# A change to a kernel

A Trainium2 kernel in raw Bass. Each change is traced through the code before it is run; then its result is given, and at the end why.

## The inputs

From the reference program:

~~~python
D_MODEL = 1024
BATCH = 1
SEQ = 256
DEPTH = 2
HEAD_DIM = 128
QBLOCK = 128
A_HEADS = 4
A_KV_RANK = 256
IDX_HEADS = 4
IDX_DIM = 64
DSA_TOPK = 256
B_HEADS = 4
CMP_LEN = 32
CMP_STRIDE = 16
SEL_BLOCK = 64
N_SEL = 8
WINDOW = 512
C_HEADS = 8
NUM_BUCKETS = 32
MAX_DISTANCE = 128
D_FF = 2816
N_EXPERTS = 8
TOP_K = 2
EXPERT_FF = 3584
RMS_EPS = 1e-6
NEG_BIG = -1e30
N_EVEN = (DEPTH + 1) // 2
N_ODD = DEPTH // 2
EVEN_SPLITS = (A_HEADS * HEAD_DIM, A_KV_RANK, IDX_HEADS * IDX_DIM, IDX_DIM, IDX_HEADS,
               B_HEADS * HEAD_DIM, 6 * HEAD_DIM, 3 * B_HEADS)
EVEN_IN = sum(EVEN_SPLITS)
MIX_EVEN = (A_HEADS + B_HEADS) * HEAD_DIM
MIX_ODD = C_HEADS * HEAD_DIM
kernel_name = 'hybrid_dsa_nsa_stickbreak_moe'
_drawn_inputs = setup_inputs
def setup_inputs(seed: int = 0) -> dict:
    key = jax.random.key(seed)
    ks = jax.random.split(key, 32)
    f32 = jnp.float32
    def nrm(k, shape, scale):
        return jax.random.normal(k, shape, f32) * scale
    def gain(k, shape):
        return 1.0 + 0.02 * jax.random.normal(k, shape, f32)
    hd = HEAD_DIM
    return {
        'x': nrm(ks[0], (BATCH, SEQ, D_MODEL), 1.0),
        'rel_bias': nrm(ks[1], (NUM_BUCKETS, A_HEADS + B_HEADS), 0.2),
        'ev_norm_mix': gain(ks[2], (N_EVEN, D_MODEL)),
        'ev_w_in': nrm(ks[3], (N_EVEN, D_MODEL, EVEN_IN), D_MODEL ** -0.5),
        'ev_kv_norm': gain(ks[4], (N_EVEN, A_KV_RANK)),
        'ev_w_uk': nrm(ks[5], (N_EVEN, A_KV_RANK, hd), A_KV_RANK ** -0.5),
        'ev_w_uv': nrm(ks[6], (N_EVEN, A_KV_RANK, hd), A_KV_RANK ** -0.5),
        'ev_cmp_pos': nrm(ks[7], (N_EVEN, 2, CMP_LEN, hd), 0.02),
        'ev_cmp_w1': nrm(ks[8], (N_EVEN, 2, CMP_LEN * hd, hd), (CMP_LEN * hd) ** -0.5),
        'ev_cmp_w2': nrm(ks[9], (N_EVEN, 2, hd, hd), hd ** -0.5),
        'ev_w_out': nrm(ks[10], (N_EVEN, MIX_EVEN, D_MODEL), MIX_EVEN ** -0.5),
        'ev_norm_ffn': gain(ks[11], (N_EVEN, D_MODEL)),
        'ev_w_gate': nrm(ks[12], (N_EVEN, D_MODEL, D_FF), D_MODEL ** -0.5),
        'ev_w_up': nrm(ks[13], (N_EVEN, D_MODEL, D_FF), D_MODEL ** -0.5),
        'ev_w_down': nrm(ks[14], (N_EVEN, D_FF, D_MODEL), D_FF ** -0.5),
        'od_norm_mix': gain(ks[15], (N_ODD, D_MODEL)),
        'od_w_qkv': nrm(ks[16], (N_ODD, D_MODEL, 3 * MIX_ODD), D_MODEL ** -0.5),
        'od_w_out': nrm(ks[17], (N_ODD, MIX_ODD, D_MODEL), MIX_ODD ** -0.5),
        'od_norm_ffn': gain(ks[18], (N_ODD, D_MODEL)),
        'od_w_router': nrm(ks[19], (N_ODD, D_MODEL, N_EXPERTS), D_MODEL ** -0.5),
        'od_w_gate': nrm(ks[20], (N_ODD, N_EXPERTS, D_MODEL, EXPERT_FF), D_MODEL ** -0.5),
        'od_w_up': nrm(ks[21], (N_ODD, N_EXPERTS, D_MODEL, EXPERT_FF), D_MODEL ** -0.5),
        'od_w_down': nrm(ks[22], (N_ODD, N_EXPERTS, EXPERT_FF, D_MODEL), EXPERT_FF ** -0.5),
        'final_norm': gain(ks[23], (D_MODEL,)),
    }
def setup_inputs(seed=0):
    import zlib
    import numpy as np
    out = dict(_drawn_inputs(seed))
    spreads = {}
    factors = {'ev_kv_norm': 8.0,
     'ev_cmp_pos': 4.459,
     'od_norm_ffn': 2.718,
     'final_norm': 8.401,
     'od_norm_mix': 3.641}
    for name, (base, spread) in spreads.items():
        noise = np.random.default_rng([zlib.crc32(name.encode()), seed]).standard_normal(out[name].shape)
        drawn = base * np.exp(spread * noise) if base else spread * noise
        out[name] = __import__('jax').numpy.asarray(drawn.astype(out[name].dtype))
    for name, factor in factors.items():
        out[name] = (out[name] * factor).astype(out[name].dtype)
    return out
~~~

## The kernel

This version passes the check below. Parts that the changes do not touch are left out, as marked.

~~~python
from contextlib import ExitStack
import numpy as np
import concourse.bass as bass
from concourse import mybir
F32 = mybir.dt.float32
F32R = mybir.dt.float32r
ALU = mybir.AluOpType
ACT = mybir.ActivationFunctionType
AX = mybir.AxisListType
P = 128
SEQ = 256
D = 1024
KD = D // P
T = SEQ // P
HD = 128
AH = BH = 4
CH = 8
RANK = 256
IDX_DIM = 64
NB = 32
MAX_DIST = 128
CMP_LEN, CMP_STRIDE = 32, 16
NCMP = (SEQ - CMP_LEN) // CMP_STRIDE + 1
NCP = NCMP + 1
# ... lines 25 to 27 left out
NE = 8
# ... lines 29 to 33 left out
W = 512
# ... lines 35 to 77 left out
def build(nc, x_d, rel_bias, ev_norm_mix, ev_w_in, ev_kv_norm, ev_w_uk, ev_w_uv, ev_cmp_pos, ev_cmp_w1,
          ev_cmp_w2, ev_w_out, ev_norm_ffn, ev_w_gate, ev_w_up, ev_w_down, od_norm_mix, od_w_qkv, od_w_out,
          od_norm_ffn, od_w_router, od_w_gate, od_w_up, od_w_down, final_norm, out_d):
    win = ev_w_in[0].rearrange("(p k) n -> p k n", k=KD)
# ... lines 82 to 101 left out
    for kind, c, q in ffn_order(FFN_CHUNKS):
# ... lines 103 to 135 left out
    buckets_d = nc.inline_tensor(bucket_rows(), "bucket_rows").ap()
    diag_d = nc.dram_tensor("bias_by_distance", [CH, SEQ + P], F32).ap()
    with ExitStack() as ctx:
        def sb(name, shape, dt=F32):
            return ctx.enter_context(nc.sbuf_tensor(name, shape, dt))
        def sem(name):
            return ctx.enter_context(nc.semaphore(name))
# ... lines 143 to 147 left out
        probT = sb("probT", [P, T, 4, P])
        xT_hi = sb("xT_hi", [P, KD, SEQ], F32R)
        xT_lo = sb("xT_lo", [P, KD, SEQ], F32R)
        gain = sb("gain", [P, 2, D])
# ... lines 152 to 158 left out
        tok = sb("tok", [P, T, W])
# ... lines 160 to 165 left out
        bucket_sb = sb("bucket_sb", [NB, SEQ + P])
        rel_sb = sb("rel_sb", [NB, CH])
# ... lines 168 to 179 left out
        stat = sb("stat", [P, 8])
# ... lines 181 to 184 left out
        cv = sb("cv", [NCP, HD])
# ... lines 186 to 200 left out
        most_i = sb("most_i", [1, 1], mybir.dt.int32)
        iota = sb("iota", [P, P])
        before = sb("before", [P, P])
        place = sb("place", [P, T, P], F32R)
# ... lines 205 to 210 stand in the diff
        akT = kv[:, 3 * SEQ:4 * SEQ]
        skT = kv[:, 4 * SEQ:5 * SEQ]
        wkT = kv[:, 5 * SEQ:6 * SEQ]
        av = kv[:, 6 * SEQ:7 * SEQ].rearrange("p (t d) -> p t d", t=T)
# ... lines 215 to 218 left out
        xg_hi, xg_lo = (h[:, 0:4, :].rearrange("p a (b s) -> p (a b) s", s=P) for h in (xT_hi, xT_lo))
        y_hi, y_lo = (h[:, 4:8, :].rearrange("p a s -> p (a s)") for h in (xT_hi, xT_lo))
# ... lines 221 to 223 left out
        hi_ready = sem("hi_ready")
        lo_ready = sem("lo_ready")
# ... lines 226 to 231 stand in the diff
        var_ready = sem("var_ready")
        std_ready = sem("std_ready")
        xs_ready = sem("xs_ready")
        xT_done = sem("xT_done")
        xT_hi_ready = sem("xT_hi_ready")
# ... lines 237 to 291 left out
        router_max = sem("router_max")
# ... lines 293 to 298 stand in the diff
        places_done = sem("places_done")
# ... lines 300 to 308 left out
        gate_ready = sem("gate_ready")
# ... lines 310 to 321 left out
        BATCH = [("dsa", 0), ("dsa", 1), ("sel", 0), ("win", 0), ("cmp", 0), ("sel", 1), ("win", 1), ("cmp", 1)]
        GROUP = [0, 1, 2, 2, 2, 3, 3, 3]
        NBATCH = len(BATCH)
        def keys(b):
            kind, t = BATCH[b]
            return P * (t + 1) if kind != "cmp" else (NCMP - CMP_STRIDE // 2 if t == 0 else NCMP)
        def key_bias(b):
            kind, t = BATCH[b]
            heads = slice(0, AH) if kind == "dsa" else slice(AH, AH + BH)
            if kind == "cmp":
                first = P * (1 - t) + CMP_LEN - 1
# ... lines 333 to 338 left out
        def score_psum(first, n):
            return ps[:, first:first + 2, :].rearrange("p a (h s) -> p (a h) s", s=SEQ)[:, :, 0:n]
# ... lines 341 to 348 left out
        GB = bounds(MOE_CHUNKS)
# ... lines 350 to 356 stand in the diff
                if n >= R:
# ... lines 358 to 360 left out
            with sp.Fori(0, NE) as e:
                for i, (kind, c, q) in enumerate(moe_order):
                    n = U_MOE + i
                    sp.wait_ge(lo_ready, at(n - R + 1, e, PER))
                    if kind == "down":
                        src = moe_down[bass.ds(e, 1), c, :, 2 * q:2 * q + 2, :].rearrange("e p j n -> (e p) j n")
                    else:
                        view = moe_gate if kind == "gate" else moe_up
                        src = view[bass.ds(e, 1), :, 4 * q:4 * q + 4, W * c:W * c + W].rearrange(
# ... lines 370 to 374 left out
        gains = [ev_norm_mix[0], ev_norm_ffn[0], od_norm_mix[0], od_norm_ffn[0], final_norm]
        def row_to_all(row):
            return bass.AP(tensor=row.tensor, offset=row.offset, ap=[[0, P], [1, row.shape[0]]])
        @block.gpsimd
        def _(pool):
# ... lines 380 to 411 left out
            pool.dma_start(gain[:, 0, :], row_to_all(gains[2])).then_inc(gain_loaded[2], 16)
            pool.wait_ge(xs_ready, 4)
            pool.dma_start(gain[:, 1, :], row_to_all(gains[3])).then_inc(gain_loaded[3], 16)
            pool.wait_ge(xs_ready, 6)
            pool.dma_start(gain[:, 0, :], row_to_all(gains[4])).then_inc(gain_loaded[4], 16)
# ... lines 417 to 432 left out
        def _(act):
            chain = [0]
            def link(ins):
                chain[0] += 1
# ... lines 437 to 451 stand in the diff
                act.wait_ge(raw_landed[n % R], at(landed(n), e, 16 * PER // R))
                if n >= H:
                    act.wait_ge(units_used, at(n - H + 1, e, PER))
                act.activation(unit(hi, n), unit(raw, n), ACT.Copy).then_inc(hi_ready, 1)
            def splits_to(n):
# ... lines 457 to 475 stand in the diff
            projected(0, 2)
            act.activation(iqT, score_psum(0, SEQ)[:, 0:2, :], ACT.Copy).then_inc(proj_copied, 1)
            act.activation(ikT, ps[:, 1, 0:SEQ], ACT.Copy).then_inc(proj_copied, 1)
            projected(1, 4)
            act.activation(qT[:, 0:4, :], score_psum(2, SEQ), ACT.Copy).then_inc(proj_copied, 1)
            for a in range(4):
                act.wait_ge(bias_flipped, a + 1)
                act.activation(bias_kT[:, 2 * a:2 * a + 2, :], ps[:, 4 + a, :].rearrange("p (h s) -> p h s", h=2),
                               ACT.Copy).then_inc(bias_copied, 1)
            projected(2, 6)
            act.activation(tok[:], ps[:, 4:6, :], ACT.Copy).then_inc(proj_copied, 1)
            for i, t in enumerate((1, 0)):
# ... lines 488 to 491 left out
                act.activation(logit_tile(0, n), score_psum(6, n), ACT.Relu, scale=IDX_DIM ** -0.5)\
# ... lines 493 to 500 stand in the diff
            act.activation(latT[:], ps[:, 4, :].rearrange("p (k s) -> p k s", k=2), ACT.Copy)\
                .then_inc(latT_copied, 1)
            projected(4, 10)
            act.activation(rawT, score_psum(0, SEQ)[:, 0:2, :], ACT.Copy).then_inc(proj_copied, 1)
            act.activation(kv[:, 4 * SEQ:6 * SEQ].rearrange("p (b s) -> p b s", b=2),
                           score_psum(0, SEQ)[:, 2:4, :], ACT.Copy).then_inc(proj_copied, 1)
            act.wait_ge(akv_done, 1)
            act.activation(akT, ps[:, 5, 0:SEQ], ACT.Copy).then_inc(akv_copied, 1)
            act.activation(av, ps[:, 5, SEQ:W].rearrange("p (t d) -> p t d", t=T), ACT.Copy).then_inc(akv_copied, 1)
            for j in range(2):
                act.wait_ge(blk_made, j + 1)
                act.activation(blk_hi[:, j], work[:, 1, W * j:W * j + W].rearrange("p (l n) -> p l n", n=NCP),
                               ACT.Copy).then_inc(blk_hi_ready, 1)
            splits_to(U_WO[0])
# ... lines 515 to 517 left out
            act.activation(ckT[:, 0:NCMP], ps[:, 4, 0:NCMP], ACT.Copy).then_inc(ckv_copied, 1)
            act.activation(cv[0:NCMP, :], ps[0:NCMP, 5, 0:HD], ACT.Copy).then_inc(ckv_copied, 1)
            splits_to(U_WO[0] + H)
            def exps(b):
                act.wait_ge(logits_ready, b + 1)
                n = keys(b)
                for h in range(4):
                    ins = act.activation(prob_tile(b, n)[:, h, :], logit_tile(b, n)[:, h, :], ACT.Exp,
                                         bias=negmax[:, b % 2, h:h + 1], accum_out=expsum[:, b % 2, h:h + 1])
                ins.then_inc(exps_done, 1)
            def copy_probT(b, n, bank):
                act.wait_ge(probT_done, b + 1)
                if n < P:
                    act.activation(probT[0:n, 0], ps[0:n, bank, :].rearrange("p (h q) -> p h q", h=4),
                                   ACT.Copy).then_inc(probT_copied, 1)
                else:
                    act.activation(probT[:, 0:n // P], ps[:, bank:bank + n // P, :].rearrange("p t (h q) -> p t h q", h=4),
                                   ACT.Copy).then_inc(probT_copied, 1)
            def heads_hi(g, heads, t, bank):
# ... lines 537 to 552 stand in the diff
                per_c = T * len(chunks)
                def to(n):
                    n = min(n, total)
                    if e is None:
                        splits_to(first + n)
                        return
                    while pos[0] < n:
                        split(first + pos[0], e)
                        pos[0] += 1
                def hT_high(c, t):
                    w = chunks[c][1]
                    act.wait_ge(hT_done, at(T * (cbase + c) + t + 1, e, per_c))
                    act.activation(hT_hi[:, 0:w // P, P * t:P * t + P],
                                   ps[:, 7, 0:w].rearrange("p (j q) -> p j q", q=P), ACT.Copy)\
                        .then_inc(hT_hi_ready, 1)
                for c, (g_end, u_end, d_end) in enumerate(ends):
                    w = chunks[c][1]
                    to(g_end + 2)
                    act.wait_ge(units_used, at(first + g_end, e, PER))
                    for t in range(T):
# ... lines 573 to 575 left out
                        act.activation(work[:, 0, W * t:W * t + w], ps[:, 4 + (4 * c + t) % 3, 0:w], ACT.Silu)\
                            .then_inc(silu_done, 1)
                    if c:
                        hT_high(c - 1, 1)
                    to(d_end + 2)
# ... lines 581 to 599 stand in the diff
                act.wait_ge(units_used, U_QKV + 2 * g + 2)
                if g < 2:
                    act.activation(qT[:, 4 * g:4 * g + 4, :], score_psum(2 * g, SEQ), ACT.Copy, scale=SCALE)\
                        .then_inc(proj_copied, 1)
                elif g < 4:
                    act.activation(bias_kT[:, 4 * g - 8:4 * g - 4, :], score_psum(2 * g, SEQ), ACT.Copy)\
                        .then_inc(proj_copied, 1)
                else:
                    act.activation(v1[:, :, W * (g - 4):W * (g - 4) + W], ps[:, 2 * g - 8:2 * g - 6, :], ACT.Copy)\
                        .then_inc(proj_copied, 1)
            splits_to(U_WO[1] + H)
# ... lines 611 to 623 left out
            for b in range(NSTICK + 1):
                if b < NSTICK:
                    stick_logs(b)
                if b:
                    t, g = STICK[b - 1]
                    stick_exps(b - 1)
                    copy_probT(NBATCH + b - 1, P * (t + 1), 0)
# ... lines 631 to 638 stand in the diff
            for t in range(T):
                act.wait_ge(router_max, t + 1)
                act.activation(rexp[:, t], rlog[:, t, 0:NE], ACT.Exp, bias=rneg[:, t:t + 1]).then_inc(router_exp, 1)
            def gathered_high(e=None):
                for b in range(2):
                    act.wait_ge(gathered, at(b + 1 if e is None else b + 3, e, 2))
                    act.activation(xg_hi[:, 4 * b:4 * b + 4, :], ps[:, 2 + b, :].rearrange("p (k s) -> p k s", k=4),
                                   ACT.Copy).then_inc(xg_hi_ready, 1)
            def y_high(e=None):
                act.wait_ge(units_used, at(U_MOE if e is not None else U_MOE + NE * PER, e, PER))
                act.activation(y_hi, ps[:, 0:2, :].rearrange("p a n -> p (a n)"), ACT.Copy).then_inc(y_hi_ready, 1)
            fits = few(act)
            with act.If(fits):
                gathered_high()
                with act.Fori(0, NE) as e:
                    pos = [0]
                    def to(n):
                        while pos[0] < min(n, PER):
                            split(U_MOE + pos[0], e)
                            pos[0] += 1
                    to(2)
                    y_high(e)
                    for c, (g_end, u_end, d_end) in enumerate(GB):
                        to(g_end + 2)
                        act.wait_ge(units_used, at(U_MOE + g_end, e, PER))
# ... lines 664 to 669 stand in the diff
                        to(d_end + 2)
                        act.wait_ge(g_hT_done, at(c + 1, e, NC))
                        act.activation(hT_hi[:, :, 0:P], ps[:, 7, :].rearrange("p (j q) -> p j q", q=P), ACT.Copy)\
                            .then_inc(g_hT_hi_ready, 1)
                    to(PER)
                    gathered_high(e)
                y_high()
# ... lines 677 to 684 stand in the diff
            def link(ins):
                chain[0] += 1
                ins.then_inc(dve_chain, 1)
                dve.wait_ge(dve_chain, chain[0])
# ... lines 689 to 693 left out
            def splits_to(n):
                while done[0] < n:
                    split(done[0])
                    done[0] += 1
            def rms(i, src, width, col, vcount):
                for t in range(T):
                    junk = work[:, t, 0:width]
                    link(dve.tensor_tensor_reduce(junk, src(t), src(t), 1.0, 0.0, ALU.mult, ALU.add,
                                                  stat[:, col + t:col + t + 1]))
                dve.tensor_scalar(stat[:, col:col + 2], stat[:, col:col + 2], 1.0 / width, EPS, ALU.mult, ALU.add)\
                    .then_inc(var_ready, 1)
                dve.wait_ge(std_ready, vcount)
                link(dve.reciprocal(stat[:, col + 2:col + 4], stat[:, col + 2:col + 4]))
            def norm(i, vcount):
                rms(i, lambda t: x[:, t, :], D, 0, vcount)
                dve.wait_ge(gain_loaded[i], 16)
                for t in range(T):
                    dve.scalar_tensor_tensor(out=work[:, t, :], in0=x[:, t, :], scalar=stat[:, 2 + t:3 + t],
                                             in1=gain[:, i % 2, :], op0=ALU.mult, op1=ALU.mult)\
                        .then_inc(xs_ready if i < 4 else out_ready, 1)
            def xT_low(i):
                for b in range(4):
                    dve.wait_ge(xT_hi_ready, 4 * i + b + 1)
# ... lines 717 to 723 stand in the diff
            xT_low(0)
            splits_to(4)
# ... lines 726 to 728 left out
            splits_to(8)
            dve.wait_ge(proj_copied, 4)
            dve.wait_ge(xT_done, 4)
            for t in range(T):
                link(dve.tensor_tensor_reduce(work[:, 1, RANK * t:RANK * t + RANK], tok[:, t, 0:RANK],
                                              tok[:, t, 0:RANK], 1.0, 0.0, ALU.mult, ALU.add, stat[:, 4 + t:5 + t]))
            dve.tensor_scalar(stat[:, 4:6], stat[:, 4:6], 1.0 / RANK, EPS, ALU.mult, ALU.add).then_inc(var_ready, 1)
# ... lines 736 to 755 left out
                link(dve.tensor_tensor(iscore[:, t, 0:n], topw[:, 0:n], iscore[:, t, 0:n], ALU.is_equal))
            index_sum(0, 1)
# ... lines 758 to 764 stand in the diff
            splits_to(10)
            dve.wait_ge(bias_flipped, 4)
            top_keys(0, 1)
            splits_to(12)
# ... lines 769 to 773 left out
            for j in range(2):
                blk = work[:, 1, W * j:W * j + W].rearrange("p (l n) -> p l n", n=NCP)
                src = rawT[:, j, :].rearrange("p (n l) -> p l n", l=half)
                dve.memset(blk[:, :, NCMP:NCP], 0.0)
# ... lines 778 to 797 left out
            def logits(b):
                kind, t = BATCH[b]
                n = keys(b)
                dve.wait_ge(scores_done, b + 1)
                lt = logit_tile(b, n)
                link(dve.scalar_tensor_tensor(out=lt, in0=score_psum(2 * (b % 2), n), scalar=SCALE, in1=key_bias(b),
                                              op0=ALU.mult, op1=ALU.add))
                if kind == "dsa":
                    out_of = iscore[:, t, 0:n].unsqueeze(1).broadcast_to([P, 4, n])
                    link(dve.scalar_tensor_tensor(out=lt, in0=out_of, scalar=NEG, in1=lt, op0=ALU.mult, op1=ALU.add))
                dve.tensor_reduce(negmax[:, b % 2, :], lt, AX.X, ALU.max, negate=True).then_inc(logits_ready, 1)
            def normalise(b):
                kind, t = BATCH[b]
                n = keys(b)
                dve.wait_ge(exps_done, b + 1)
                iv = inv[:, b % 2, :]
                link(dve.reciprocal(iv, expsum[:, b % 2, :]))
                if kind != "dsa":
                    br = ("cmp", "sel", "win").index(kind)
                    link(dve.tensor_tensor(iv, iv, gates[:, t, 4 * br:4 * br + 4], ALU.mult))
                pt = prob_tile(b, n)
                dve.tensor_tensor(pt, pt, iv.unsqueeze(2).broadcast_to([P, 4, n]), ALU.mult)\
                    .then_inc(probs_ready, 1)
            def heads_lo(i, heads, t, bank):
                dve.wait_ge(oT_hi_ready, i + 1)
                dve.tensor_tensor(xT_lo[:, heads, P * t:P * t + P], ps[:, bank, :].rearrange("p (h q) -> p h q", h=4),
                                  xT_hi[:, heads, P * t:P * t + P].bitcast(F32), ALU.subtract).then_inc(oT_ready, 1)
# ... lines 825 to 834 stand in the diff
            def add_out(layer):
                for n in range(2):
                    splits_to(min(U_WO[layer] + 2 * n + 4, U_MOE))
                    dve.wait_ge(units_used, U_WO[layer] + 2 * n + 2)
                    for t in range(T):
                        xs = x[:, t, W * n:W * n + W]
                        link(dve.tensor_tensor(xs, xs, ps[:, 2 * n + t, :], ALU.add))
            add_out(0)
            splits_to(U_FFN + H - 1)
            norm(1, 3)
            xT_low(1)
            def ffn(chunks, first, e=None, cbase=0):
# ... lines 847 to 849 left out
                def to(n):
                    n = min(n, total)
                    if e is None:
                        splits_to(first + n)
                        return
                    while pos[0] < n:
                        split(first + pos[0], e)
                        pos[0] += 1
# ... lines 858 to 864 left out
                for c, (g_end, u_end, d_end) in enumerate(ends):
# ... lines 866 to 870 left out
                    dve.wait_ge(units_used, at(first + u_end, e, PER))
# ... lines 872 to 882 left out
                dve.wait_ge(units_used, at(first + total, e, PER))
# ... lines 884 to 908 left out
            def stick(b):
# ... lines 910 to 912 left out
                if b >= 2:
                    dve.wait_ge(probT_done, NBATCH + b - 1)
# ... lines 915 to 958 left out
            dve.tensor_copy(most_i[:], most[:]).then_inc(count_ready, 1)
            def make_place(e=None):
                col = slice(0, 1) if e is None else bass.ds(e + 1, 1)
# ... lines 962 to 975 left out
            def add_scattered(i, e=None):
                first = 0 if e is not None else 4 * NE
                if i == 0:
                    dve.wait_ge(gate_ready, at(1 if e is not None else NE + 1, e, 1))
                    if e is None:
                        dve.wait_ge(scatter_added, first)
                dve.wait_ge(scattered, at(first + i + 1, e, 4))
                xs = x[:, i // 2, W * (i % 2):W * (i % 2) + W]
                dve.scalar_tensor_tensor(out=xs, in0=ps[:, 2 + i % 2, :], scalar=gate_col[:, i // 2:i // 2 + 1],
# ... lines 985 to 993 stand in the diff
                    pos = [0]
                    def to(n):
                        while pos[0] < min(n, PER):
                            split(U_MOE + pos[0], e)
                            pos[0] += 1
                    to(2)
                    y_low(e)
                    for c, (g_end, u_end, d_end) in enumerate(GB):
                        to(u_end + 1)
                        dve.wait_ge(units_used, at(U_MOE + u_end, e, PER))
# ... lines 1004 to 1006 left out
                        dve.tensor_tensor(work[:, 1, 0:W], work[:, 0, 0:W], ps[:, 4 + (2 * c + 1) % 3, :], ALU.mult)\
# ... lines 1008 to 1011 left out
                        if c == 3:
                            dve.wait_ge(scatter_added, at(4, e, 4))
                            dve.tensor_copy(gate_col[:], rgate[:, :, bass.ds(e, 1)].rearrange("p t o -> p (t o)"))\
                                .then_inc(gate_ready, 1)
# ... lines 1016 to 1034 left out
        def _(pe):
# ... lines 1036 to 1062 left out
            def project(first, banks):
                for q in range(2):
# ... lines 1065 to 1067 left out
                    for t in range(T):
                        ts = slice(P * t, P * t + P)
                        for k in range(4):
                            ins = three(ps[:, banks[t], :], xT_hi[:, 4 * q + k, ts], xT_lo[:, 4 * q + k, ts],
                                        wh[:, k, :], wl[:, k, :], q == 0 and k == 0, q == 1 and k == 3)
                    ins.then_inc(units_used, 1)
            def transpose_x(i):
                pe.wait_ge(xs_ready, 2 * i + 2)
                for b in range(4):
                    for k in range(2):
                        for t in range(T):
                            o = k * SEQ + t * P
# ... lines 1080 to 1086 stand in the diff
            project_T(0, 3, 0, (384, 16))
            project_T(2, 4, 2)
# ... lines 1089 to 1114 left out
            for k in range(2):
                for t in range(T):
# ... lines 1117 to 1122 stand in the diff
                for k in range(2):
# ... lines 1124 to 1129 stand in the diff
                                   ident[0:CMP_LEN, 0:CMP_LEN])
            ins.then_inc(pos_done, 1)
# ... lines 1132 to 1149 left out
            def scores(b):
                kind, t = BATCH[b]
                n = keys(b)
                if b >= 2:
                    pe.wait_ge(logits_ready, b - 1)
                kT = {"dsa": akT, "sel": skT, "win": wkT, "cmp": ckT}[kind]
                out = score_psum(2 * (b % 2), n)
                for h in range(4):
                    hq = h if kind == "dsa" else AH + h
                    ins = pe.matmul(out[:, h, :], qT[:, hq, P * t:P * t + P], kT[:, 0:n], start=True, stop=True)
                ins.then_inc(scores_done, 1)
            def transpose_probs(b, b_tile, n, bank):
                for c in range(max(n // P, 1)):
                    m = min(n, P)
                    for h in range(4):
                        ins = pe.transpose(ps[0:m, bank + c, P * h:P * h + P], prob_tile(b_tile, n)[:, h, P * c:P * c + m],
# ... lines 1166 to 1189 stand in the diff
                for n in range(2):
                    project(U_WO[layer] + 2 * n, (2 * n, 2 * n + 1))
            project_out(0)
            transpose_x(1)
            def ffn(chunks, first, e=None, cbase=0):
# ... lines 1195 to 1279 left out
            for b in range(NSTICK):
# ... lines 1281 to 1293 left out
                pe.wait_ge(probT_copied, NBATCH + b + 1)
                for h in range(4):
                    hd = 4 * g + h
                    for c in range(n // P):
                        ins = pe.matmul(ps[:, 2 + b % 2, P * h:P * h + P], v1[:, c, HD * hd:HD * hd + HD],
                                        probT[:, c, h, :], start=(h == 0 and c == 0), stop=(h == 3),
                                        skip_group_check=True)
# ... lines 1301 to 1317 left out
            pe.matmul(ps[:, 4, 32:40], ones[:, 0:P], pk[1], start=False, stop=True).then_inc(places_done, 1)
# ... lines 1319 to 1332 left out
            def scatter(i, e=None):
                first = 0 if e is not None else 4 * NE
                if i == 0:
                    pe.wait_ge(y_ready, at(1 if e is not None else NE + 1, e, 1))
                    pe.wait_ge(gate_ready, at(1 if e is not None else NE + 1, e, 1))
                if i >= 2:
                    pe.wait_ge(scatter_added, at(first + i - 1, e, 4))
# ... lines 1340 to 1417 left out
~~~

## The check

Each version is built for the chip and then run in the instruction-level simulator with its race detector on. The run must end, and the outputs must be finite and agree with the reference within bounds. A version can fail by a data race, a semaphore race, a deadlock, NaN or inf, wrong values, a read of memory that it has not written, or a refusal by the build. The simulator fills memory that was never written with NaN and refuses most reads of bytes that still belong to an earlier tile. The race detector takes semaphore waits and drains, with what follows from them, as order. Queue order serves between TensorE's matmuls and transposes, except in the row-tile case below; on another engine it does not order a compute instruction's write after an earlier compute instruction's read, whatever the distance. It also counts as data races, when nothing orders them, two engines on one PSUM bank and 32-partition quadrant, reads included; two matmuls from different row tiles of one tiling mode into one bank and quadrant; and two Pool instructions in which different Q7 cores both read or both write the same 16 partitions, the cores being counted from each operand's start partition. A wait on an engine's compute instruction covers its earlier compute instructions. Most reads of SBUF or PSUM bytes last written under another tensor's name are refused, padding included.

## Change 1, to the kernel above

~~~diff
--- before.py
+++ after.py
@@ -205,6 +205,7 @@
         placeT = sb("placeT", [P, SEQ], F32R)
         gate_col = sb("gate_col", [P, T])
         ones = sb("ones", [P, SEQ])
+        root = sb("root", [P, 1])
         ps = ctx.enter_context(nc.psum_tensor("ps", [P, 8, W], F32))
         iqT = kv[:, 0:2 * SEQ].rearrange("p (b s) -> p b s", b=2)
         ikT = kv[:, 2 * SEQ:3 * SEQ]
@@ -226,6 +227,7 @@
         units_used = sem("units_used")
         x_loaded = sem("x_loaded")
         gain_loaded = [sem(f"gain_loaded{i}") for i in range(5)]
+        buckets_loaded = sem("buckets_loaded")
         small_loaded = sem("small_loaded")
         ident_ready = sem("ident_ready")
         flip_ready = sem("flip_ready")
@@ -293,6 +295,7 @@
         router_exp = sem("router_exp")
         y_added = sem("y_added")
         iota_ready = sem("iota_ready")
+        ones_ready = sem("ones_ready")
         xs_hi_ready = sem("xs_hi_ready")
         xs_lo_ready = sem("xs_lo_ready")
         picks_ready = sem("picks_ready")
@@ -350,7 +353,7 @@
         NC = len(MOE_CHUNKS)
         def few(eng):
             eng.wait_ge(count_ready, 1)
-            return eng.value_load(most_i[0:1, 0:1], min_val=0, max_val=SEQ) <= P
+            return eng.value_load(most_i[0:1, 0:1], min_val=0, max_val=SEQ) <= 8
         @block.sync
         def _(sp):
             for n, (pieces, a, b) in enumerate(units):
@@ -437,15 +440,15 @@
                 ins.then_inc(act_chain, 1)
                 act.wait_ge(act_chain, chain[0])
             act.dma_start(x[:], x_d[0].rearrange("(t p) d -> p t d", p=P)).then_inc(x_loaded, 16)
-            act.dma_start(rel_sb[:], rel_bias).then_inc(small_loaded, 16)
-            act.dma_start(bucket_sb[:], buckets_d).then_inc(small_loaded, 16)
+            act.dma_start(gain[:, 0, :], row_to_all(gains[0])).then_inc(gain_loaded[0], 16)
+            act.dma_start(rel_sb[:], rel_bias).then_inc(buckets_loaded, 16)
+            act.dma_start(bucket_sb[:], buckets_d).then_inc(buckets_loaded, 16)
             act.dma_start(pos_sb[:], ev_cmp_pos[0].rearrange("j l d -> l j d")).then_inc(small_loaded, 16)
             act.dma_start(wuk[:], ev_w_uk[0].rearrange("(p k) d -> p k d", k=2)).then_inc(small_loaded, 16)
             act.dma_start(wuv[:], ev_w_uv[0].rearrange("(p k) d -> p k d", k=2)).then_inc(small_loaded, 16)
             act.dma_start(w2[:], ev_cmp_w2[0].rearrange("j p d -> p j d")).then_inc(small_loaded, 16)
             act.dma_start(kv_gain[:], row_to_all(ev_kv_norm[0])).then_inc(small_loaded, 16)
             act.dma_start(wr[:], od_w_router[0].rearrange("(p k) e -> p k e", k=KD)).then_inc(small_loaded, 16)
-            act.dma_start(gain[:, 0, :], row_to_all(gains[0])).then_inc(gain_loaded[0], 16)
             act.dma_start(gain[:, 1, :], row_to_all(gains[1])).then_inc(gain_loaded[1], 16)
             done = [0]
             def split(n, e=None):
@@ -457,19 +460,23 @@
                 while done[0] < n:
                     split(done[0])
                     done[0] += 1
-            def norm(i):
-                act.wait_ge(var_ready, i + 1)
-                act.activation(stat[:, 2:4], stat[:, 0:2], ACT.Sqrt).then_inc(std_ready, 1)
-                if i < 4:
-                    for b in range(4):
-                        act.wait_ge(xT_done, 4 * i + b + 1)
-                        act.activation(xT_hi[:, 2 * b:2 * b + 2, :],
-                                       ps[:, b, :].rearrange("p (k s) -> p k s", k=2), ACT.Copy)\
-                            .then_inc(xT_hi_ready, 1)
+            def norm_std(count, col=0):
+                act.activation(root[:], root[:], ACT.Sqrt)
+                act.wait_ge(var_ready, count)
+                act.activation(stat[:, col + 2:col + 4], stat[:, col:col + 2], ACT.Sqrt).then_inc(std_ready, 1)
+            def xT_high(i):
+                for b in range(4):
+                    act.wait_ge(xT_done, 4 * i + b + 1)
+                    act.activation(xT_hi[:, 2 * b:2 * b + 2, :],
+                                   ps[:, b, :].rearrange("p (k s) -> p k s", k=2), ACT.Copy)\
+                        .then_inc(xT_hi_ready, 1)
+            act.wait_ge(ones_ready, 1)
+            splits_to(1)
+            norm_std(1)
             act.wait_ge(diag_done, 1)
             act.activation(diag_sb[:], ps[0:CH, 7, 0:SEQ + P], ACT.Copy).then_inc(diag_copied, 1)
             splits_to(H)
-            norm(0)
+            xT_high(0)
             def projected(g, n):
                 splits_to(n + 2)
                 act.wait_ge(units_used, n)
@@ -493,8 +500,7 @@
                     .then_inc(idx_relu, 1)
             act.wait_ge(small_copied, 1)
             act.activation(gates[:], small[:, :, 4:16], ACT.Sigmoid).then_inc(gates_ready, 1)
-            act.wait_ge(var_ready, 2)
-            act.activation(stat[:, 6:8], stat[:, 4:6], ACT.Sqrt).then_inc(std_ready, 1)
+            norm_std(2, 4)
             projected(3, 8)
             act.activation(qT[:, 4:8, :], score_psum(2, SEQ), ACT.Copy).then_inc(proj_copied, 1)
             act.wait_ge(latT_done, 1)
@@ -537,16 +543,16 @@
                 act.activation(xT_hi[:, heads, P * t:P * t + P], ps[:, bank, :].rearrange("p (h q) -> p h q", h=4),
                                ACT.Copy).then_inc(oT_hi_ready, 1)
             exps(0)
+            exps(1)
             for b in range(NBATCH):
-                if b + 1 < NBATCH:
-                    exps(b + 1)
                 copy_probT(b, keys(b), 4)
                 g = GROUP[b]
                 if b + 1 == NBATCH or GROUP[b + 1] != g:
                     act.wait_ge(pv_done, b + 1)
                     heads_hi(g, slice(4 * (g // 2), 4 * (g // 2) + 4), g % 2, 6 + g % 2)
+                if b + 2 < NBATCH:
+                    exps(b + 2)
             splits_to(U_FFN + H - 1)
-            norm_base = 1
             def ffn(chunks, first, e=None, cbase=0):
                 pos, ends = [0], bounds(chunks)
                 total = len(ffn_order(chunks))
@@ -581,19 +587,11 @@
                     hT_high(c, 0)
                 hT_high(len(chunks) - 1, 1)
                 to(total)
-            act.wait_ge(var_ready, 3)
-            act.activation(stat[:, 2:4], stat[:, 0:2], ACT.Sqrt).then_inc(std_ready, 1)
-            def xT_high(i):
-                for b in range(4):
-                    act.wait_ge(xT_done, 4 * i + b + 1)
-                    act.activation(xT_hi[:, 2 * b:2 * b + 2, :],
-                                   ps[:, b, :].rearrange("p (k s) -> p k s", k=2), ACT.Copy)\
-                        .then_inc(xT_hi_ready, 1)
+            norm_std(3)
             xT_high(1)
             ffn(FFN_CHUNKS, U_FFN)
             splits_to(U_QKV + H)
-            act.wait_ge(var_ready, 4)
-            act.activation(stat[:, 2:4], stat[:, 0:2], ACT.Sqrt).then_inc(std_ready, 1)
+            norm_std(4)
             xT_high(2)
             for g in range(6):
                 splits_to(U_QKV + 2 * g + 4)
@@ -631,8 +629,7 @@
                     act.wait_ge(pv_done, NBATCH + b)
                     heads_hi(4 + b - 1, slice(4 * g, 4 * g + 4), t, 2 + (b - 1) % 2)
             splits_to(U_MOE)
-            act.wait_ge(var_ready, 5)
-            act.activation(stat[:, 2:4], stat[:, 0:2], ACT.Sqrt).then_inc(std_ready, 1)
+            norm_std(5)
             act.activation(wr_hi[:], wr[:], ACT.Copy).then_inc(wr_hi_ready, 1)
             xT_high(3)
             act.activation(xs_hi[:], work[:, 0:T, :], ACT.Copy).then_inc(xs_hi_ready, 1)
@@ -664,6 +661,7 @@
                         if c:
                             act.wait_ge(g_h_done, at(c, e, NC))
                         act.activation(work[:, 0, 0:W], ps[:, 4 + 2 * c % 3, :], ACT.Silu).then_inc(g_silu_done, 1)
+                        to(u_end + 2)
                         if c == 2:
                             act.wait_ge(placeT_done, at(1, e, 1))
                             act.activation(placeT[:], ps[:, 2, 0:SEQ], ACT.Copy).then_inc(placeT_ready, 1)
@@ -677,8 +675,7 @@
             with act.Else():
                 with act.Fori(0, NE) as e:
                     ffn(MOE_CHUNKS, U_MOE, e, len(FFN_CHUNKS))
-            act.wait_ge(var_ready, 6)
-            act.activation(stat[:, 2:4], stat[:, 0:2], ACT.Sqrt).then_inc(std_ready, 1)
+            norm_std(6)
         @block.vector
         def _(dve):
             chain = [0]
@@ -717,7 +714,8 @@
                     dst = xT_lo[:, 2 * b:2 * b + 2, :]
                     dve.tensor_tensor(dst, ps[:, b, :].rearrange("p (k s) -> p k s", k=2),
                                       xT_hi[:, 2 * b:2 * b + 2, :].bitcast(F32), ALU.subtract).then_inc(xT_ready, 1)
-            dve.memset(ones[:], 1.0)
+            dve.memset(root[:], 1.0)
+            dve.memset(ones[:], 1.0).then_inc(ones_ready, 1)
             dve.wait_ge(x_loaded, 16)
             norm(0, 1)
             splits_to(2)
@@ -758,7 +756,7 @@
             index_sum(1, 0)
             dve.wait_ge(std_ready, 2)
             link(dve.reciprocal(stat[:, 6:8], stat[:, 6:8]))
-            dve.wait_ge(small_loaded, 16 * 8)
+            dve.wait_ge(small_loaded, 16 * 6)
             for t in range(T):
                 dve.scalar_tensor_tensor(out=tok[:, t, 0:RANK], in0=tok[:, t, 0:RANK], scalar=stat[:, 6 + t:7 + t],
                                          in1=kv_gain[:], op0=ALU.mult, op1=ALU.mult).then_inc(lat_ready, 1)
@@ -825,10 +823,13 @@
             dve.wait_ge(bias_masked, 1)
             dve.wait_ge(gates_masked, 1)
             logits(0)
+            logits(1)
+            normalise(0)
             for b in range(NBATCH):
                 if b + 1 < NBATCH:
-                    logits(b + 1)
-                normalise(b)
+                    normalise(b + 1)
+                if b + 2 < NBATCH:
+                    logits(b + 2)
                 g = GROUP[b]
                 if b + 1 == NBATCH or GROUP[b + 1] != g:
                     heads_lo(g, slice(4 * (g // 2), 4 * (g // 2) + 4), g % 2, 6 + g % 2)
@@ -985,9 +986,9 @@
                                          in1=xs, op0=ALU.mult, op1=ALU.add).then_inc(scatter_added, 1)
             fits = few(dve)
             dve.wait_ge(iota_ready, 3)
+            link(dve.memset(placeT[:].bitcast(F32), 0.0))
+            dve.memset(gate_col[:], 0.0).then_inc(gate_ready, 1)
             with dve.If(fits):
-                link(dve.memset(placeT[:].bitcast(F32), 0.0))
-                dve.memset(gate_col[:], 0.0).then_inc(gate_ready, 1)
                 make_place()
                 gathered_low()
                 with dve.Fori(0, NE) as e:
@@ -1080,7 +1081,7 @@
                             ins = pe.transpose(ps[:, b, o:o + P], work[:, t, 2 * b + k::KD], ident[:])
                     ins.then_inc(xT_done, 1)
                 pe.wait_ge(xT_ready, 4 * i + 4)
-            pe.wait_ge(small_loaded, 16 * 8)
+            pe.wait_ge(buckets_loaded, 32)
             pe.matmul(ps[0:CH, 7, 0:SEQ + P], rel_sb[:], bucket_sb[:], start=True, stop=True).then_inc(diag_done, 1)
             pe.wait_ge(ident_ready, 2)
             transpose_x(0)
@@ -1117,6 +1118,7 @@
                     ins = pe.transpose(ps[:, 4, k * SEQ + t * P:k * SEQ + t * P + P], tok[:, t, k:RANK:2], ident[:])
             ins.then_inc(latT_done, 1)
             pe.wait_ge(latT_copied, 1)
+            pe.wait_ge(small_loaded, 16 * 6)
             for k in range(2):
                 pe.matmul(ps[:, 5, 0:SEQ], wuk[:, k, :], latT[:, k, :], start=(k == 0), stop=(k == 1))
             for t in range(T):
@@ -1124,6 +1126,7 @@
                     ins = pe.matmul(ps[:, 5, SEQ + HD * t:SEQ + HD * t + HD], latT[:, k, P * t:P * t + P], wuv[:, k, :],
                                     start=(k == 0), stop=(k == 1))
             ins.then_inc(akv_done, 1)
+            pe.wait_ge(small_loaded, 16 * 6)
             pe.wait_ge(idx_relu, 2)
             for j in range(2):
                 ins = pe.transpose(ps[:, 7, CMP_LEN * j:CMP_LEN * j + CMP_LEN], pos_sb[:, j, :],
@@ -1166,24 +1169,25 @@
                                            ident[:])
                 ins.then_inc(probT_done, 1)
             scores(0)
+            scores(1)
             for b in range(NBATCH):
                 kind, t = BATCH[b]
                 n, g = keys(b), GROUP[b]
-                if b + 1 < NBATCH:
-                    scores(b + 1)
                 pe.wait_ge(probs_ready, b + 1)
                 transpose_probs(b, b, n, 4)
+                if b + 2 < NBATCH:
+                    scores(b + 2)
                 first = b == 0 or GROUP[b - 1] != g
                 if first and g >= 2:
                     pe.wait_ge(oT_ready, g - 1)
                 pe.wait_ge(probT_copied, b + 1)
-                for h in range(4):
-                    for c in range(max(n // P, 1)):
-                        m = min(n, P)
-                        val = {"dsa": av[:, c, :], "sel": tok[:, c, RANK:RANK + HD],
-                               "win": tok[:, c, RANK + HD:W], "cmp": cv[0:min(m, NCMP), :]}[kind]
-                        ins = pe.matmul(ps[:, 6 + g % 2, P * h:P * h + P], val, probT[0:m, c, h, :],
-                                        start=(first and h == 0 and c == 0), stop=(h == 3), skip_group_check=True)
+                for c in range(max(n // P, 1)):
+                    m = min(n, P)
+                    val = {"dsa": av[:, c, :], "sel": tok[:, c, RANK:RANK + HD],
+                           "win": tok[:, c, RANK + HD:W], "cmp": cv[0:min(m, NCMP), :]}[kind]
+                    ins = pe.matmul(ps[:, 6 + g % 2, :], val, probT[0:m, c].rearrange("p h q -> p (h q)"),
+                                    start=(first and c == 0), stop=(b + 1 == NBATCH or GROUP[b + 1] != g),
+                                    skip_group_check=True)
                 ins.then_inc(pv_done, 1)
             def project_out(layer):
                 pe.wait_ge(oT_ready, 4 * layer + 4)
~~~

### Trace

1. The hunks in order:
   - Adds `root` [P, 1], `buckets_loaded` and `ones_ready`.
   - `few` compares with 8 instead of P.
   - ACT: `gain` half 0 loads earlier; `rel_sb` and `bucket_sb` signal `buckets_loaded`.
   - ACT: `norm` becomes `norm_std` (Sqrt on `root`, then on `stat`) and `xT_high`; all six norms use it.
   - ACT: `exps` runs ahead differently; `to(u_end + 2)` is added in the gathered loop.
   - DVE: memsets of `root` and `ones`; the small wait is 96; `logits`/`normalise` are reordered; `placeT` and `gate_col` memsets leave the If.
   - PE: waits 32 on `buckets_loaded` and later 96 on `small_loaded`; `scores` is moved; value matmuls take N=512 in bank 6 or 7.

2. Who writes `root` before its first read? DVE runs `dve.memset(root[:], 1.0)`, then the `ones` memset with `.then_inc(ones_ready, 1)`. ACT does `act.wait_ge(ones_ready, 1)` first, and a wait on an engine's compute instruction covers its earlier compute instructions. All 128 partitions are written. The tensor adds 4 bytes per partition before padding, and sqrt of 1 stays 1.

3. Each later `norm_std` reads and rewrites `root`. Is the previous call's write ordered on ACT? The `std_ready` increment sits on the Sqrt after it.
   - Calls 1 to 2: DVE waits 1, makes `xs_ready`, PE transposes, ACT waits `xT_done` in `xT_high(0)`.
   - Calls 2 to 3: DVE waits 2, makes `lat_ready`, PE raises `latT_done`, and ACT waits for it. The PE wait on `lat_ready` is in omitted lines, but reading normalised `tok` needs it; `pv_done` and `probs_ready` give another path.
   - Calls 3 to 4, 4 to 5 and 5 to 6: `xT_high(1)`, `(2)` and `(3)` wait on transposes that follow DVE's std wait.
   
   Every pair has a chain. Columns also agree: `norm_std(2, 4)` maps 4:6 to 6:8.

4. Can the early `norm_std(1)` stall startup? ACT waits `ones_ready`, splits unit 0, and waits `var_ready` 1. DVE's `rms` needs only `x_loaded` for that. DVE then needs `gain_loaded[0]`, already queued. PE's diagonal matmul needs only `buckets_loaded`. ACT then copies bank 7 and does `splits_to(H)`, with no printed dependence of `var_ready` on those. No cycle.

5. Load counts. `buckets_loaded` has two DMAs, so 32 is the full count. `small_loaded` has pos, wuk, wuv, w2, kv_gain and wr: six, so 96 is full. The Trainium skill's DMA page says only the full count means all data landed, and both waits are full.
   - PE reads `wuk` and `wuv` after its new wait; `pos_sb` and later `w2` follow.
   - DVE waits 96 before `kv_gain`.
   - ACT's `wr_hi` copy has no direct wait; it used to rely on `diag_done`. Is `wr` ordered now? ACT waits `akv_done`, which PE raises after waiting 96. Ordered.
   
   Omitted Pool lines show no wait on this semaphore in print.

6. Reordered batches, PE side. b=0: `probs_ready` 1, transposes into bank 4, `scores(2)` into banks 0 and 1 after `logits_ready` 1. b=3: `scores(5)` into banks 2 and 3 after `logits_ready` 4, so `logits(3)` has read them. b=6 and 7 issue none. Banks 4 and 5: transposes of b+1 follow the matmuls of b, which waited `probT_copied` b+1. `copy_probT(b+1)` waits for transposes after the matmuls that read `probT`; the TensorE page states that matmuls complete in order. `ckT` for b=4 is copied before `exps(0)`, hence before `probs_ready` 1.

7. SBUF slots. The definitions of `logit_tile` and `prob_tile` are omitted; before the change neighbouring batches were already live together. `logits(b + 2)` follows `normalise(b + 1)`, so `exps_done` is at least b+2: the logits and `negmax[b % 2]` of b are free. `exps(b + 2)` follows `copy_probT(b)`, whose `probT_done` b+1 implies `probs_ready` b+1: the probabilities and `expsum[b % 2]` are free. Does `inv[b % 2]` race with DVE's own earlier read? `normalise(b + 2)` waits `exps_done` b+3, which follows that same `probT_done`, so the read is covered.

8. Deadlock over the three engines:
   - b=0: DVE does `logits(0)`, `logits(1)`, `normalise(0)`, `normalise(1)`. PE transposes 0 and issues `scores(2)`, so `logits(2)` can run. ACT copies 0, PE raises `pv_done` 1, ACT does `heads_hi` then `exps(2)`; DVE does `heads_lo`.
   - b=2: PE needs `oT_ready` 1, given at b=0. `scores(4)` stands before that wait.
   - b=5: PE needs `oT_ready` 2, given at DVE's b=1.
   - b=7: neither `normalise(8)` nor `exps(9)` exists; `heads_hi` waits `pv_done` 8.
   
   Every wait points backward.

9. Value matmul. `probT[0:m, c]` is [m, 4, 128], contiguous as 512 columns; output is [128, 512] fp32, exactly one bank. Start clears at the first batch of the group with c=0, and everything else accumulates over all heads. For cmp, m is 7 or 15, and `cv[0:min(m, NCMP)]` matches. For b=1, stop is set at c=0 and c=1; the PSUM page says `last_mm` has no observable effect, and group checks are skipped. The same sums result, legally.

10. Which branch runs? 256 tokens with two picks give 512 over 8 experts, so the largest count is at least 64, above 8. `few` is false on every engine and Else always runs; the gathered code, including `to(u_end + 2)`, is only built. ACT's Else is `ffn(MOE_CHUNKS, U_MOE, e, len(FFN_CHUNKS))`, the dense form over both token tiles, so skipping a gather loses no token.

11. Does Else leave a build-time count wrong? DVE's `link` adds to `chain[0]` at build. The `placeT` link formerly stood in the If; untaken, it would leave the final `rms` waiting one too high. The hunk places it before the If, so both paths count it. `make_place` runs in a loop, where a plain link count would not fit; its body and DVE's Else are left out. `gate_ready` gets an increment that Else does not wait on in the printed lines.

12. Does Else overwrite `work` too early? ACT's Silu writes `work[:, 0]` after its own `xs_hi` read, and the `count_ready` wait covers earlier DVE reads. DVE's wait for ACT's `xs_hi` is in omitted lines. PE also passes `count_ready` if it uses `few`, covering DVE reads of bank 4. Semaphore targets in `hT_high` use `cbase + c` with stride `per_c`, consistent with T increments per chunk. The rest of this path is not printed.

13. Weighing: no printed line yields a certain fault. The riskiest new access is the repeated in-place read of `root`, closed by the `std_ready` wait on DVE and the `xT_done` wait on ACT, or its `latT_done` wait between calls 2 and 3. The larger uncertainty is the newly exercised Else, whose chain count the hoisted `link(dve.memset(placeT...))` keeps right. The forecast is a pass.

Verdict before the run: it passes the check (chance of passing: 80 in 100).

### Result

The version passed the check.

## Why change 1 passed

A near version deadlocked:

~~~text
DeadlockException: Deadlock detected!
simulate(): machine quiescent with 10 timeline(s) still parked — deadlock:
  Core 0: DVE waits for an instruction of its own.
  The program has branches, so an instruction said to be still to come may never run.
  Core 0: DVE is stuck at I-2952 (CustomDveAnt, kernel.py:701): dve_chain (Sem203) is 123 and must be >= 124. DVE I-7920 (ISA, kernel.py:701) would add 1, but comes 1 instruction after this wait, on the same engine; 1 more instruction would add to it.
[cut]
~~~

From that version to this one (the hunks that bear on the fault; 20 others are left out):

~~~diff
--- before.py
+++ after.py
@@ -986,7 +987,7 @@
             fits = few(dve)
             dve.wait_ge(iota_ready, 3)
+            link(dve.memset(placeT[:].bitcast(F32), 0.0))
+            dve.memset(gate_col[:], 0.0).then_inc(gate_ready, 1)
             with dve.If(fits):
-                link(dve.memset(placeT[:].bitcast(F32), 0.0))
-                dve.memset(gate_col[:], 0.0).then_inc(gate_ready, 1)
                 make_place()
                 gathered_low()
~~~

The place where this change could most easily have broken is the final norm on DVE. `few` now tests `<= 8`. 512 picks over 8 experts give some expert at least 64, so the If body is skipped and Else runs.

`link` does `chain[0] += 1` while the program is built, whichever branch later runs, and then emits a wait for that absolute count. In the near version `link(dve.memset(placeT[:].bitcast(F32), 0.0))` stood inside `with dve.If(fits):`. Its increment was counted but never executed.

The message shows exactly that deficit of one: `dve_chain` "is 123 and must be >= 124". DVE is stuck in the `tensor_tensor_reduce` chain of `rms`, and the next increment comes after the wait on the same engine. The message names no call, but it counts one more instruction that would add after I-7920. That fits the last norm, where only the second reduce and the `reciprocal` are left to add.

This version puts that link before the If, so both paths execute it and the count agrees. The deciding rule comes from the code (`link`) and is confirmed by the message.

The other risks close too. `root` is written before `ones_ready`, and its rewrites are ordered through `std_ready` and then `xT_done`, or `latT_done` between calls 2 and 3. The load counts are full at 32 and 96. `scores(b + 2)` waits for `logits_ready` b+1.

On a chip. No chip run of this version is shown, and a pass in the simulator leaves that open.

The trace in hindsight. The forecast was right. Step 11 decided it: an untaken `placeT` link leaves the final `rms` "waiting one too high", which the near run shows as 123 against 124. Step 10's bound of 64, above 8, recounts correctly and explains why Else runs. Steps 6 to 9 recount correctly for semaphore targets, banks and key counts 7 and 15. Steps 3, 7, 11 and 12 leaned partly on left-out lines: the PE wait on `lat_ready`, the tile definitions, `make_place`, DVE's Else, and DVE's wait for ACT's `xs_hi`. The pass settles these doubts for the simulator only. Step 13 called `root` the riskiest new access but named the newly exercised Else and its hoisted link as the larger uncertainty; the near run shows that the link is the place that fails when it stays in the If.

To carry over. When a threshold change makes a runtime branch go the other way, check every build-time counter advanced inside the untaken branch against the absolute semaphore waits that follow it. An increment counted there but not executed leaves the later wait one too high.
